# A change to a kernel

A Trainium2 kernel in Tile. Each change is traced through the code before it is run; then its result is given, and at the end why.

## The inputs

From the reference program:

~~~python
D_MODEL = 1024
BATCH = 1
SEQ = 1024
DEPTH = 1
N_NSA_HEADS = 8
NSA_KV_GROUPS = 2
NSA_HEAD_DIM = 64
CMP_LEN = 32
CMP_STRIDE = 16
CMP_HIDDEN = 256
SLC_BLOCK = 64
SLC_TOP_N = 16
WINDOW = 512
N_MLA_HEADS = 8
MLA_NOPE_DIM = 64
MLA_ROPE_DIM = 32
MLA_V_DIM = 64
MLA_Q_LORA = 256
MLA_KV_LORA = 128
ROPE_THETA = 10000.0
MIX_WIDTH = N_NSA_HEADS * NSA_HEAD_DIM + N_MLA_HEADS * MLA_V_DIM
D_FF = -(-8 * D_MODEL // (3 * 256)) * 256
D_PLE = 256
QBLK = 128
ALPHA = (2 * DEPTH) ** 0.25
BETA = (8 * DEPTH) ** -0.25
LN_EPS = 1e-5
RMS_EPS = 1e-6
NEG_INF = -1e30
FORCE_SCORE = 1e6
NSA_KV_W = NSA_KV_GROUPS * NSA_HEAD_DIM
IN_SPLITS = (N_NSA_HEADS * NSA_HEAD_DIM, NSA_KV_W, NSA_KV_W, NSA_KV_W, NSA_KV_W, NSA_KV_W, NSA_KV_W,
             3 * N_NSA_HEADS, MLA_Q_LORA, MLA_KV_LORA, MLA_ROPE_DIM)
D_IN = sum(IN_SPLITS)
kernel_name = 'hybrid_nsa_mla_deepnorm_block'
_first_inputs = setup_inputs
_narrow_inputs = setup_inputs
~~~

The reference program's inputs, by name, type and shape:

~~~text
x: float32 [1, 1024, 1024]
p: float32 [1, 1, 1024, 256]
w_in: float32 [1, 1024, 1720]
w_ck1: float32 [1, 2048, 256]
w_ck2: float32 [1, 256, 64]
pos_ck: float32 [1, 32, 64]
w_cv1: float32 [1, 2048, 256]
w_cv2: float32 [1, 256, 64]
pos_cv: float32 [1, 32, 64]
mla_q_norm: float32 [1, 256]
w_uq: float32 [1, 256, 768]
mla_kv_norm: float32 [1, 128]
w_ukv: float32 [1, 128, 1024]
w_out: float32 [1, 1024, 1024]
ln1_g: float32 [1, 1024]
ln1_b: float32 [1, 1024]
w_up: float32 [1, 1024, 5632]
w_down: float32 [1, 2816, 1024]
ln2_g: float32 [1, 1024]
ln2_b: float32 [1, 1024]
w_ple_gate: float32 [1, 1024, 1024]
w_ple: float32 [1, 256, 1024]
ln3_g: float32 [1, 1024]
ln3_b: float32 [1, 1024]
~~~

## The kernel

This version passes the check below. Parts that the changes do not touch are left out, as marked.

~~~python
import math
import numpy as np
import concourse.bass as bass
import concourse.tile as tile
from concourse import mybir
F32 = mybir.dt.float32
F32R = mybir.dt.float32r
AF = mybir.ActivationFunctionType
OP = mybir.AluOpType
PSUM = bass.MemoryType.PSUM
T = 1024
D = 1024
KT = D // 128
NB = T // 128
DH = 64
NCMP = 63
CSTEP = 16
HID = 256
WIN = 512
FF = 2816
NF = FF // 128
QL = 256
HM = 8
QKD = 96
ALPHA = 2.0 ** 0.25
LN_EPS = 1e-5
RMS_EPS = 1e-6
BIG = 1e33
LOWEST = 1e30
GELU_C = math.sqrt(2.0 / math.pi)
SLOTS = 43
HALVES = 8
PVLAG = 1
LAG = 1
SLOT = 64 + T
def f(ap):
    return ap.bitcast(F32)
def build(tc, A, out, dbg=None, stop=None):
    with tc.tile_pool(name="sb", bufs=1) as sb, tc.tile_pool(name="ps", bufs=1, space=PSUM) as ps_, tc.manual_schedule():
        body(tc, sb, ps_, A, out, dbg, stop)
def body(tc, sb, ps_, A, out, dbg, stop):
    nc = tc.nc
    pe, act, dve, pool = nc.tensor, nc.scalar, nc.vector, nc.gpsimd
    def dump(name, ap):
        if dbg is not None and name in dbg:
            nc.sync.dma_start(dbg[name], f(ap) if ap.dtype == F32R else ap)
    def slot(dt=F32, n=SLOT):
        return sb.tile([128, SLOT], dt, name="b", tag="b", bufs=SLOTS)[:, :n]
    def hslot(dt=F32, n=512):
        return sb.tile([128, 512], dt, name="h", tag="h", bufs=HALVES)[:, :n]
    def small(shape, tag, bufs, dt=F32):
        return sb.tile(shape, dt, name=tag, tag=tag, bufs=bufs)
    def bank():
        return ps_.tile([128, 512], F32, name="p", tag="p", bufs=8)
    def hi_lo(h, l, x, eng="act"):
        if eng == "act":
            act.activation(h, x, AF.Copy)
        else:
            pool.tensor_scalar(h, x, 1.0, 1.0, op0=OP.mult, op1=OP.mult)
        dve.tensor_sub(l, x, f(h))
    def mm3(ps, ah, al, bh, bl, start, stop):
        pe.matmul(ps, ah, bh, start=start, stop=False)
        pe.matmul(ps, ah, bl, start=False, stop=False)
        pe.matmul(ps, al, bh, start=False, stop=stop)
    def load_small(name, shape):
        t = sb.tile(shape, F32, name=name)
        nc.sync.dma_start(t, A[name])
        return t
    items = []
    for k in range(0, KT, 2):
        items += [(("x", k), A["xT"][k], T, "act"),
                  (("B", k), A["wB"][:, k:k + 2, :].rearrange("p k n -> p (k n)"), 768, "pool"),
                  (("x", k + 1), A["xT"][k + 1], T, "act")]
    for k in range(0, KT, 2):
        items.append((("A", k), A["wA"][:, k:k + 2, :].rearrange("p k n -> p (k n)"), 624, "pool"))
    def proj_item(ct):
        items.append((("T", ct), A["wT"][ct].rearrange("p k n -> p (k n)"), 1024, "pool"))
# ... lines 78 to 83 left out
    for nm in ("k", "v"):
        items.append(((nm, "2"), A[f"wc{nm}2"].rearrange("p k n -> p (k n)"), 256, "pool"))
    for ct in (5, 0, 1, 2, 3):
        proj_item(ct)
    for k in range(2):
        items.append((("uq", k), A["wuq"][:, k, :], 768, "pool"))
    items.append((("ukv", 0), A["wukv"], 1024, "pool"))
    for k in range(KT):
        items.append((("out", k), A["wout"][k], D, "pool"))
    for i in range(NF):
        items += [(("up", i, j), A["wup"][i, :, j, :], D, "pool") for j in range(2)]
        if i % 2 and i > 1:
            items[-1:-1] = [(("down", i - 3 + j), A["wdown"][i - 3 + j], D, "pool") for j in range(2)]
    items += [(("down", NF - 2 + j), A["wdown"][NF - 2 + j], D, "pool") for j in range(2)]
    for k in range(2):
        items.append((("p", k), A["pT"][k], T, "pool"))
        items.append((("ple", k), A["wple"][k], D, "pool"))
    for k in range(KT):
        items.append((("gate", k), A["wgate"][k], D, "pool"))
    where = {it[0]: i for i, it in enumerate(items)}
    assert len(where) == len(items)
    raw, parts = {}, {}
    at = {"dma": 0, "split": 0}
    def fetch(to):
        while at["dma"] < min(to, len(items)):
            key, src, n, eng = items[at["dma"]]
            raw[key] = slot(n=n)
            step = n if key[0] != "x" else 512
            for c in range(0, n, step):
                nc.sync.dma_start(raw[key][:, c:c + step], src[:, c:c + step])
            at["dma"] += 1
    def split(to):
        fetch(to)
        while at["split"] < min(to, len(items)):
            key, src, n, eng = items[at["split"]]
            r = raw.pop(key)
            h, l = slot(F32R, n), slot(F32R, n)
            step = n if key[0] != "x" else 512
            for c in range(0, n, step):
                hi_lo(h[:, c:c + step], l[:, c:c + step], r[:, c:c + step], eng)
            parts[key] = (h, l)
            at["split"] += 1
    def get(key, ahead=1, dma=3):
        i = where[key] + 1
        split(i + ahead)
        fetch(i + dma)
        return parts.pop(key)
    fetch(6)
    ident = sb.tile([128, 128], F32, name="ident")
    half = sb.tile([128, 1], F32, name="half")
    gate = sb.tile([128, NB, 24], F32, name="gate")
    kpe = sb.tile([128, NB, 32], F32, name="kpe")
    rstd = sb.tile([128, 2, NB, 2], F32, name="rstd")
    dve.memset(half, -0.5)
    X = {}
    def natural(tag, n, evac, first):
        banks = [bank() for _ in range(NB)]
        for kk in range(0, KT, 2):
            if first:
                X[kk] = get(("x", kk), 3, 9)
                X[kk + 1] = get(("x", kk + 1), 3, 9)
            wh, wl = get((tag, kk))
            for k in (kk, kk + 1):
                c = slice((k - kk) * n, (k - kk + 1) * n)
                for tb in range(NB):
                    ts = slice(tb * 128, tb * 128 + 128)
                    mm3(banks[tb][:, :n], X[k][0][:, ts], X[k][1][:, ts], wh[:, c], wl[:, c],
                        k == 0, k == KT - 1)
                    if k == KT - 1:
                        evac(tb, banks[tb])
    lat = [slot(n=768).rearrange("p (t n) -> p t n", t=2) for _ in range(NB // 2)]
    def evac_b(tb, ps):
        t = lat[tb // 2][:, tb % 2, :]
        if tb % 2:
            act.activation(t, ps[:, :384], AF.Copy)
        else:
            dve.tensor_copy(t, ps[:, :384])
    natural("B", 384, evac_b, True)
    nc.sync.dma_start(ident, A["ident"])
    cs = load_small("cs", [128, NB, 64])
    def rms():
        for tb in range(NB):
            sq = hslot(n=QL)
            t = lat[tb // 2][:, tb % 2, :]
            act.activation(sq, t[:, :QL], AF.Square, scale=1.0 / 16.0, accum_out=rstd[:, 0, tb, 0:1])
            act.activation(sq[:, :128], t[:, QL:], AF.Square, accum_out=rstd[:, 0, tb, 1:2])
        dve.tensor_scalar(rstd[:, 0, :, 0], rstd[:, 0, :, 0], 1.0, RMS_EPS, op0=OP.mult, op1=OP.add)
        dve.tensor_scalar(rstd[:, 0, :, 1], rstd[:, 0, :, 1], 1.0 / 128, RMS_EPS, op0=OP.mult, op1=OP.add)
        pool.tensor_tensor(rstd[:, 1, :, :], rstd[:, 0, :, :],
                           half.rearrange("p (a b) -> p a b", a=1).to_broadcast([128, NB, 2]), op=OP.pow)
    VV = [[slot(F32R, T).rearrange("p (t a d) -> p t a d", t=NB, a=2) for g in range(2)] for br in range(2)]
    def evac_a(tb, ps):
        for br in range(2):
            for g in range(2):
                v = ps[:, br * 128 + g * 64:br * 128 + g * 64 + 64]
                h, l = VV[br][g][:, tb, 0, :], VV[br][g][:, tb, 1, :]
                act.activation(h, v, AF.Copy)
                dve.tensor_sub(l, v, f(h))
        g = gate[:, tb, :]
        act.activation(g, ps[:, 288:312], AF.Exp, scale=-1.0)
        t = hslot(n=64).rearrange("p (a d) -> p a d", a=2)
        dve.tensor_mul(t[:, 0, :], ps[:, 256:288], cs[:, tb, :32])
        dve.tensor_mul(t[:, 1, :16], ps[:, 272:288], cs[:, tb, 32:48])
        dve.tensor_mul(t[:, 1, 16:], ps[:, 256:272], cs[:, tb, 48:])
        dve.tensor_add(kpe[:, tb, :], t[:, 0, :], t[:, 1, :])
        dve.tensor_scalar(g, g, 1.0, None, op0=OP.add)
        dve.reciprocal(g, g)
    natural("A", 312, evac_a, False)
    rms()
    QS = [None] * 8
    KS = [[None, None], [None, None]]
    KW = [[None, None], [None, None]]
    KC2 = [None, None]
    def evac_q(ct, hf, ps):
        ts = slice(hf * 512, hf * 512 + 512)
        for o in (0, 1):
            h = 2 * ct + o
            if hf == 0:
                QS[h] = slot(F32R, T)
            sc = -0.125 * 2.0 ** (h + 1)
            r = slice(64 * o, 64 * o + 64)
            r2 = slice(64 - 64 * o, 128 - 64 * o)
            act.activation(QS[h][r, ts], ps[r, :], AF.Copy, scale=sc)
            dve.scalar_tensor_tensor(QS[h][r2, ts], ps[r, :], sc, f(QS[h][r, ts]),
                                     op0=OP.mult, op1=OP.subtract)
    def evac_k(K, off):
        def go(ct, hf, ps):
            ts = slice(off + hf * 512, off + hf * 512 + 512)
            for g in (0, 1):
                if hf == 0:
                    K[g] = [slot(F32R, off + T), slot(F32R, off + T)]
                r = slice(64 * g, 64 * g + 64)
                r2 = slice(64 - 64 * g, 128 - 64 * g)
                h, l = K[g]
                act.activation(h[r, ts], ps[r, :], AF.Copy)
                dve.tensor_sub(l[r, ts], ps[r, :], f(h[r, ts]))
                act.activation(h[r2, ts], ps[r, :], AF.Copy)
                dve.tensor_sub(l[r2, ts], ps[r, :], f(h[r, ts]))
        return go
    def evac_c(i):
        def go(ct, hf, ps):
            if hf == 0:
                KC2[i] = slot(n=T).rearrange("p (g u) -> p g u", g=2)
            us = slice(hf * 256, hf * 256 + 256)
            for g in (0, 1):
                src = ps[64 * g:64 * g + 64, :].rearrange("p (u two) -> p two u", two=2)
                for par in (0, 1):
                    dst = KC2[i][64 * par:64 * par + 64, g, us]
                    if par:
                        dve.tensor_copy(dst, src[:, par, :])
                    else:
                        act.activation(dst, src[:, par, :], AF.Copy)
        return go
    def proj_t(ct, evac):
        wh, wl = get(("T", ct))
        for hf in range(2):
            ps = bank()
            ts = slice(hf * 512, hf * 512 + 512)
            for k in range(KT):
                c = slice(k * 128, k * 128 + 128)
                mm3(ps, wh[:, c], wl[:, c], X[k][0][:, ts], X[k][1][:, ts], k == 0, k == KT - 1)
            evac(ct, hf, ps)
    N2 = 2 * NCMP
    cpos = [load_small(n, [128, CSTEP]) for n in ("posk", "posv")]
    VC = sb.tile([64, 2, 2, DH], F32R, name="VC")
# ... lines 249 to 262 left out
    def comp_mm(i):
        ph = [bank(), bank()]
# ... lines 265 to 277 left out
        return ph
    def comp_act(ph):
        gl, hh, hl = slot(n=256), slot(F32R, 256), slot(F32R, 256)
        gl4 = gl.rearrange("p (m g c) -> p m g c", m=2, g=2)
# ... lines 282 to 300 left out
    hv = comp_act(phv)
    proj_t(4, evac_k(KS, 64))
    (hh, hl), (w2h, w2l) = hk, get(("k", "2"))
    pk = bank()
    for m in range(2):
        s = slice(m * 128, m * 128 + 128)
        mm3(pk[:, :128], w2h[:, s], w2l[:, s], hh[:, s], hl[:, s], m == 0, m == 1)
    for g in range(2):
        act.activation(KS[g][0][:, :64], pk[:, g * 64:g * 64 + 64], AF.Copy)
        dve.tensor_sub(KS[g][1][:, :64], pk[:, g * 64:g * 64 + 64], f(KS[g][0][:, :64]))
    (hh, hl), (w2h, w2l) = hv, get(("v", "2"))
    pv = bank()
    for g in range(2):
        for m in range(2):
            a = slice(m * 128 + g * 64, m * 128 + g * 64 + 64)
            b = slice(m * 128, m * 128 + 64)
            mm3(pv[:64, g * 64:g * 64 + 64], hh[:, a], hl[:, a], w2h[:, b], w2l[:, b], m == 0, m == 1)
    for g in range(2):
        act.activation(VC[:, g, 0, :], pv[:64, g * 64:g * 64 + 64], AF.Copy)
        dve.tensor_sub(VC[:, g, 1, :], pv[:64, g * 64:g * 64 + 64], f(VC[:, g, 0, :]))
    proj_t(5, evac_k(KW, 0))
    Ds = slot(n=T)
    nc.sync.dma_start(Ds, A["Ds"])
    Dw = load_small("Dw", [128, 128])
    Dc = load_small("Dc", [128, 120])
    for ct in range(4):
        proj_t(ct, evac_q)
    X.clear()
    MX = {}
    def mix_tile(part, tb):
        if (part, tb // 2) not in MX:
            MX[part, tb // 2] = slot(n=T).rearrange("p (t k q) -> p t k q", t=2, k=4)
        return MX[part, tb // 2][:, tb % 2]
    def scores(W, n, terms, segs, st):
        nch = -(-n // 512)
        step = (-(-n // nch) + 1) // 2 * 2
        seen = set()
        for c in range(nch):
            a0, a1 = c * step, min(n, (c + 1) * step)
            ps = bank()
            for i, (q, k) in enumerate(terms):
                pe.matmul(ps[:, :a1 - a0], q, k[:, a0:a1], start=i == 0, stop=i == len(terms) - 1)
            for (c0, c1, bias, scale, m) in segs:
                b0, b1 = max(a0, c0), min(a1, c1)
                if b0 >= b1:
                    continue
                init = st[:, m:m + 1] if m in seen else LOWEST
                seen.add(m)
                dve.tensor_tensor_reduce(out=W[:, b0:b1], in0=ps[:, b0 - a0:b1 - a0],
                                         in1=bias[:, b0 - c0:b1 - c0], op0=OP.add, op1=OP.min,
                                         scale=scale, scalar=init, accum_out=st[:, m:m + 1])
    class Unit:
        def __init__(self, n, segs, gates, guard, qk):
            self.n, self.segs, self.gates, self.guard, self._qk = n, segs, gates, guard, qk
        def qk(self):
            self.st = small([128, 6], "st", 24)
            self.W = slot(n=self.n)
            self._qk(self)
        def ex(self):
            k, st = len(self.segs), self.st
            for m, (c0, c1) in enumerate(self.segs):
                act.activation(self.W[:, c0:c1], self.W[:, c0:c1], AF.Exp, bias=st[:, m:m + 1], scale=-1.0,
                               accum_out=st[:, k + m:k + m + 1])
        def sm(self):
            k, st = len(self.segs), self.st
            if self.guard:
                dve.tensor_scalar(st[:, k:k + 1], st[:, k:k + 1], 1e-30, None, op0=OP.max)
            dve.reciprocal(st[:, 2 * k:3 * k], st[:, k:2 * k])
            for m, (c0, c1) in enumerate(self.segs):
                pool.tensor_scalar(self.W[:, c0:c1], self.W[:, c0:c1], st[:, 2 * k + m:2 * k + m + 1],
                                   self.gates[m], op0=OP.mult, op1=OP.mult)
    def nsa_unit(g, hh, qb, br):
        h = 4 * g + hh
        slope = 2.0 ** -(h + 1)
        k0 = max(0, qb - 4)
        n = 64 + 128 * (qb + 1) if br == 0 else 128 * (qb + 1 - k0)
        gt = gate[:, qb, 3 * h:3 * h + 3]
        def qk(u):
            q = QS[h][:, qb * 128:qb * 128 + 128]
            if br == 0:
                scores(u.W, n, [(q, KS[g][0]), (q, KS[g][1])],
                       [(0, 64, Dc[:, 56 - 8 * qb:120 - 8 * qb], slope, 0),
                        (64, n, Ds[:, T - 128 * (qb + 1):], slope, 1)], u.st)
            elif qb < 4:
                scores(u.W, n, [(q, KW[g][0]), (q, KW[g][1])],
                       [(0, n, Ds[:, T - n:], slope, 0)], u.st)
            else:
                scores(u.W, n, [(q, KW[g][0][:, k0 * 128:]), (q, KW[g][1][:, k0 * 128:])],
                       [(0, 128, Dw, slope, 0), (128, n, Ds[:, T - n + 128:], slope, 0)], u.st)
        if br == 0:
            return Unit(n, [(0, 64), (64, n)], [gt[:, 0:1], gt[:, 1:2]], qb == 0, qk)
        return Unit(n, [(0, n)], [gt[:, 2:3]], False, qk)
    class Group:
        def __init__(self, units, steps, first, fin):
            self.units, self.steps, self.first, self.fin = units, steps, first, fin
    state = {}
    held = []
    def tr(G, s):
        col, rows, u0, v = G.steps[s]
        pt = bank()
        th, tl = hslot(F32R), hslot(F32R)
        for i in range(u0, 4):
            pe.transpose(pt[:rows, i * 128:i * 128 + 128], G.units[i].W[:, col:col + rows], ident)
        c = slice(u0 * 128, 512)
        act.activation(th[:rows, c], pt[:rows, c], AF.Copy)
        dve.tensor_sub(tl[:rows, c], pt[:rows, c], f(th[:rows, c]))
        held.append((G, s, th, tl))
    def pvm():
        G, s, th, tl = held.pop(0)
# ... lines 410 to 423 left out
    def slices(G, nsl):
        n = len(G.steps)
        def sl(a, b):
            def go():
                for s in range(a, b):
                    tr(G, s)
                    while len(held) > PVLAG:
                        pvm()
            return go
        cut = [round(i * n / nsl) for i in range(nsl + 1)]
        return [sl(a, b) for a, b in zip(cut[:-1], cut[1:])]
    def fold(ps):
        t = hslot()[:64, :]
        act.activation(t, ps[64:128, :], AF.Copy)
        return t
    def nsa_fin(g, qb):
        def go(ps):
            t = fold(ps)
            pv4 = ps[:64, :].rearrange("p (a b q) -> p b a q", a=2, b=2)
            t4 = t.rearrange("p (a b q) -> p b a q", a=2, b=2)
            M = mix_tile(0, qb)
            for o in range(2):
                dve.tensor_add(M[64 * o:64 * o + 64, 2 * g:2 * g + 2, :], pv4[:, o], t4[:, o])
        return go
    def mla_fin(h, q0):
        def go(ps):
            t = fold(ps)
            r = slice(64 * (h % 2), 64 * (h % 2) + 64)
            for i in range(0, 4, 2):
                mix_tile(1, q0 + i)
                c = slice(i * 128, i * 128 + 256)
                dve.tensor_add(MX[1, (q0 + i) // 2][r, :, h // 2, :],
                               ps[:64, c].rearrange("p (t q) -> p t q", t=2),
                               t[:, c].rearrange("p (t q) -> p t q", t=2))
        return go
    M = {}
    SC = QKD ** -0.5
    def lat_weights():
        M["wuq"] = [get(("uq", k), 0, 2 - k) for k in range(2)]
        M["gq"] = load_small("gq", [128, 2])
        M["gkv"] = load_small("gkv", [128, 1])
        M["cT"] = (slot(F32R, T), slot(F32R, T))
    def lat_a(tb):
        def go():
            t = lat[tb // 2][:, tb % 2, :]
            pool.tensor_scalar(t[:, :QL], t[:, :QL], rstd[:, 1, tb, 0:1], 1.0, op0=OP.mult, op1=OP.mult)
            pool.tensor_scalar(t[:, QL:], t[:, QL:], rstd[:, 1, tb, 1:2], 1.0, op0=OP.mult, op1=OP.mult)
        return go
    def lat_b(tb):
        def go():
            t = lat[tb // 2][:, tb % 2, :]
            ts = slice(tb * 128, tb * 128 + 128)
            pt = bank()
            for k in range(3):
                pe.transpose(pt[:, k * 128:k * 128 + 128], t[:, k * 128:k * 128 + 128], ident)
            qh, ql = [hslot(F32R, 256).rearrange("p (k n) -> p k n", k=2) for _ in range(2)]
            ch, cl = M["cT"]
            for (h, l, p, g) in ((qh[:, 0, :], ql[:, 0, :], pt[:, :128], M["gq"][:, 0:1]),
                                 (qh[:, 1, :], ql[:, 1, :], pt[:, 128:256], M["gq"][:, 1:2]),
                                 (ch[:, ts], cl[:, ts], pt[:, 256:384], M["gkv"][:, 0:1])):
                act.activation(h, p, AF.Copy, scale=g)
                dve.scalar_tensor_tensor(l, p, g, f(h), op0=OP.mult, op1=OP.subtract)
            M["qc", tb] = qh, ql
        return go
    def lat_c(tb):
        def go():
            qh, ql = M.pop(("qc", tb))
            c4 = cs[:, tb, :].rearrange("p (o d) -> p o d", o=1)
            for i in range(2):
                if tb % 2 == 0:
                    M["qn", i, tb // 2] = slot(n=768).rearrange("p (t h d) -> p t h d", t=2, h=4)
                qn = M["qn", i, tb // 2][:, tb % 2]
                pq = bank()
                for k in range(2):
                    wh, wl = M["wuq"][k]
                    c = slice(i * 384, i * 384 + 384)
                    mm3(pq[:, :384], qh[:, k, :], ql[:, k, :], wh[:, c], wl[:, c], k == 0, k == 1)
                act.activation(qn.rearrange("p h d -> p (h d)"), pq[:, :384], AF.Copy, scale=-SC)
                t = hslot(n=256).rearrange("p (a h d) -> p a h d", a=2, h=4)
                dve.tensor_mul(t[:, 0, :, :], qn[:, :, 64:], c4[:, :, :32].to_broadcast([128, 4, 32]))
                dve.tensor_mul(t[:, 1, :, :16], qn[:, :, 80:], c4[:, :, 32:48].to_broadcast([128, 4, 16]))
                dve.tensor_mul(t[:, 1, :, 16:], qn[:, :, 64:80], c4[:, :, 48:].to_broadcast([128, 4, 16]))
                dve.tensor_add(qn[:, :, 64:], t[:, 0, :, :], t[:, 1, :, :])
            if tb == NB - 1:
                M.pop("wuq")
                lat.clear()
        return go
    def lat_pe():
        M["wkv"] = get(("ukv", 0), 0, 0)
        M["tri"] = slot(n=WIN + 128)
        nc.sync.dma_start(M["tri"], A["tri"])
        M["k"] = [(slot(F32R, T), slot(F32R, T)) for _ in range(2)]
        for hf in range(2):
            pt = bank()
            for i in range(4):
                pe.transpose(pt[:32, i * 128:i * 128 + 128], kpe[:, 4 * hf + i, :], ident)
            ts = slice(hf * 512, hf * 512 + 512)
            (h0, l0), (h1, l1) = M["k"]
            act.activation(h0[64:96, ts], pt[:32, :], AF.Copy)
            dve.tensor_sub(l0[64:96, ts], pt[:32, :], f(h0[64:96, ts]))
            act.activation(h1[64:96, ts], pt[:32, :], AF.Copy)
            dve.tensor_sub(l1[64:96, ts], pt[:32, :], f(h0[64:96, ts]))
    def lat_v(b, tb):
        def go():
            if tb % 2 == 0:
                M["v", b, tb // 2] = slot(F32R, T).rearrange("p (t h a d) -> p t h a d", t=2, h=4, a=2)
            V = M["v", b, tb // 2]
            ts = slice(tb * 128, tb * 128 + 128)
            c = slice(512 + b * 256, 768 + b * 256)
            (wh, wl), (ch, cl) = M["wkv"], M["cT"]
            p = bank()
            mm3(p[:, :256], ch[:, ts], cl[:, ts], wh[:, c], wl[:, c], True, True)
            p4 = p[:, :256].rearrange("p (h d) -> p h d", h=4)
            act.activation(V[:, tb % 2, :, 0, :], p4, AF.Copy)
            dve.tensor_sub(V[:, tb % 2, :, 1, :], p4, f(V[:, tb % 2, :, 0, :]))
        return go
    def lat_k(h):
        def go():
            (wh, wl), (ch, cl) = M["wkv"], M["cT"]
            c = slice(h * 64, h * 64 + 64)
            kh, kl = M["k"][h % 2]
            for hf in range(2):
                ts = slice(hf * 512, hf * 512 + 512)
                p = bank()
                mm3(p[:64, :], wh[:, c], wl[:, c], ch[:, ts], cl[:, ts], True, True)
                act.activation(kh[:64, ts], p[:64, :], AF.Copy)
                dve.tensor_sub(kl[:64, ts], p[:64, :], f(kh[:64, ts]))
        return go
    def lat_q(h):
        def go():
            M["q", h] = (slot(F32R, T), slot(F32R, T))
            qh, ql = M["q", h]
            for hf in range(2):
                p = bank()
                for i in range(4):
                    tb = 4 * hf + i
                    pe.transpose(p[:QKD, i * 128:i * 128 + 128],
                                 M["qn", h // 4, tb // 2][:, tb % 2, h % 4, :], ident)
                ts = slice(hf * 512, hf * 512 + 512)
                act.activation(qh[:QKD, ts], p[:QKD, :], AF.Copy)
                dve.tensor_sub(ql[:QKD, ts], p[:QKD, :], f(qh[:QKD, ts]))
        return go
    def mla_unit(h, qb):
        n = 128 * (qb + 1)
        def qk(u):
            (qh, ql), (kh, kl) = M["q", h], M["k"][h % 2]
            qs = slice(qb * 128, qb * 128 + 128)
            terms = [(qh[:QKD, qs], kh[:QKD, :]), (ql[:QKD, qs], kh[:QKD, :]), (qh[:QKD, qs], kl[:QKD, :])]
            tri = M["tri"]
            segs = []
            if n > 512:
                segs.append((0, n - 512, tri[:, :n - 512], 1.0, 0))
            w = min(n, 512)
            segs.append((n - w, n, tri[:, WIN + 128 - w:], 1.0, 0))
            scores(u.W, n, terms, segs, u.st)
        return Unit(n, [(0, n)], [1.0], False, qk)
    def pipeline(groups, hooks):
        pend = []
        t = 0
        prev = None
        for gi, G in enumerate(groups):
            for i, u in enumerate(G.units):
                u.qk()
                if prev is not None:
                    prev.sm()
                for hk in hooks.get((gi, i), []):
                    hk()
                while pend and pend[0][0] <= t:
                    pend.pop(0)[1]()
                u.ex()
                prev = u
                t += 1
            for k, s in enumerate(slices(G, 4)):
                pend.append((t + LAG + k, s))
        prev.sm()
        while pend:
            pend.pop(0)[1]()
        while held:
            pvm()
    groups = []
    for g in range(2):
        for qb in range(NB):
            for br in range(2):
                units = [nsa_unit(g, hh, qb, br) for hh in range(4)]
                def val(br, g, kb):
                    return lambda: VV[br][g][:, kb, :, :].rearrange("p a d -> p (a d)")
                if br == 0:
                    steps = [(64 + 128 * kb, 128, 0, val(0, g, kb)) for kb in range(qb + 1)]
                    steps.append((0, 64, 0, lambda g=g: VC[:, g, :, :].rearrange("p a d -> p (a d)")))
                    groups.append(Group(units, steps, True, None))
                else:
                    k0 = max(0, qb - 4)
                    steps = [(128 * (kb - k0), 128, 0, val(1, g, kb)) for kb in range(k0, qb + 1)]
                    groups.append(Group(units, steps, False, nsa_fin(g, qb)))
    hooks = {}
    def hook(gi, i, fn):
        hooks.setdefault((gi, i), []).append(fn)
    def lv(h, kb):
        return lambda: M["v", h // 4, kb // 2][:, kb % 2, h % 4, :, :].rearrange("p a d -> p (a d)")
    NG = len(groups)
    hook(16, 0, lat_weights)
    for tb in range(NB):
        hook(17 + tb, 0, lat_a(tb))
        hook(17 + tb, 2, lat_b(tb))
        hook(18 + tb, 0, lat_c(tb))
    hook(27, 0, lat_pe)
    hook(29, 0, lat_k(0))
    hook(30, 0, lat_q(0))
    for tb in range(NB):
        hook(NG + tb // 4, tb % 4, lat_v(0, tb))
        hook(NG + 6 + tb // 4, tb % 4, lat_v(1, tb))
    for h in range(HM):
        if h:
            hook(NG + 2 * h - 1, 0, lat_k(h))
            hook(NG + 2 * h - 1, 2, lat_q(h))
        for q0 in (0, 4):
            steps = [(kb * 128, 128, max(0, kb - q0), lv(h, kb)) for kb in range(q0 + 4)]
            groups.append(Group([mla_unit(h, q0 + i) for i in range(4)], steps, True, mla_fin(h, q0)))
    if stop == 1:
        groups = groups[:NG]
    pipeline(groups, hooks)
    M.clear()
    if stop == 1 or stop == 2:
        for part in range(stop):
            for tb in range(NB):
                dump(f"MX{part}{tb}", mix_tile(part, tb))
        return
    def layer_norm(x, gb):
        g, b = gb
        s = small([128, 16], "ls", 4)
        for i in range(2):
            dve.bn_stats(s[:, 6 * i:6 * i + 6], x[:, i * 512:i * 512 + 512])
        dve.bn_aggr(s[:, 12:14], s[:, :12])
        dve.tensor_scalar(s[:, 14:15], s[:, 13:14], LN_EPS, None, op0=OP.add)
        pool.tensor_tensor(s[:, 15:16], s[:, 14:15], half, op=OP.pow)
        dve.tensor_scalar(x, x, s[:, 12:13], s[:, 15:16], op0=OP.subtract, op1=OP.mult)
        dve.tensor_mul(x, x, g)
        dve.tensor_add(x, x, b)
    def load_ln(i):
        r = []
        for n in (f"ln{i}_g", f"ln{i}_b"):
            t = slot(n=D)
            a = A[n]
            nc.sync.dma_start(t, bass.AP(tensor=a.tensor, offset=a.offset, ap=[[0, 128], [1, D]]))
            r.append(t)
        return r
    ln = load_ln(1)
    WO = [get(("out", k), 0, 2) for k in range(KT)]
    acc = [None] * NB
    X1, XR, MH = {}, {}, {}
    def out_load(tb):
        XR[tb] = slot(n=D)
        nc.sync.dma_start(XR[tb], A["x"][tb * 128:tb * 128 + 128, :])
    def out_split(tb):
        mh, ml = slot(F32R, T), slot(F32R, T)
        for part in range(2):
            c = slice(part * 512, part * 512 + 512)
            hi_lo(mh[:, c], ml[:, c], mix_tile(part, tb).rearrange("p k q -> p (k q)"))
        MH[tb] = mh, ml
    def out_proj(tb):
        mh, ml = MH.pop(tb)
        xr = XR.pop(tb)
        acc[tb] = slot(n=D)
        for c in range(2):
            p = bank()
            cs_ = slice(c * 512, c * 512 + 512)
            for k in range(KT):
                ks = slice(k * 128, k * 128 + 128)
                mm3(p, mh[:, ks], ml[:, ks], WO[k][0][:, cs_], WO[k][1][:, cs_], k == 0, k == KT - 1)
            dve.scalar_tensor_tensor(acc[tb][:, cs_], xr[:, cs_], ALPHA, p, op0=OP.mult, op1=OP.add)
        layer_norm(acc[tb], ln)
    def tr_x1(tb):
# ... lines 696 to 699 left out
        for b in range(2):
            p = bank()
            for i in range(4):
                k = 4 * b + i
                pe.transpose(p[:, i * 128:i * 128 + 128], acc[tb][:, k * 128:k * 128 + 128], ident)
            for j in range(2):
                h, l = [a[:, :, q * 128:q * 128 + 128] for a in X1[hf, 2 * b + j]]
                src = p[:, j * 256:j * 256 + 256].rearrange("p (k t) -> p k t", k=2)
                act.activation(h, src, AF.Copy)
                dve.tensor_sub(l, src, f(h))
    out_load(0)
    out_load(1)
    out_split(0)
    for tb in range(NB):
        if tb + 2 < NB:
            out_load(tb + 2)
        if tb + 1 < NB:
            out_split(tb + 1)
        out_proj(tb)
        if 2 <= tb < 6:
            tr_x1(tb - 2)
    WO = None
    if stop == 3:
        for tb in range(NB):
            dump(f"X1{tb}", acc[tb])
        return
    H = {}
    def ffn_up(i, between=None):
        hh, hl = slot(F32R, T), slot(F32R, T)
        p = {}
        m = {}
        w = [None, None]
        order = [(0, 0), (0, 1), (1, 0), (1, 1)] if between is None else [(0, 0), (1, 0), (0, 1), (1, 1)]
        for n, (j, hf) in enumerate(order):
            if w[j] is None:
                w[j] = get(("up", i, j))
            p[j, hf] = bank()
            for k in range(KT):
                xh, xl = [a[:, k % 2, :] for a in X1[hf, k // 2]]
                c = slice(k * 128, k * 128 + 128)
                mm3(p[j, hf], w[j][0][:, c], w[j][1][:, c], xh, xl, k == 0, k == KT - 1)
            ts = slice(hf * 512, hf * 512 + 512)
            if j == 0:
                m[hf] = hslot()
                act.activation(m[hf], p[j, hf], AF.Silu)
            else:
                dve.tensor_mul(m[hf], m[hf], p[j, hf])
                hi_lo(hh[:, ts], hl[:, ts], m[hf], "act")
            if between is not None and n < 2:
                between(n)
        H[i] = (hh, hl)
    def ffn_down(fs, after):
        wd = {i: get(("down", i)) for i in fs}
        for tb in range(NB):
# ... lines 754 to 779 left out
    def after2(tb):
        layer_norm(acc[tb], ln2)
    def tr_x2(tb):
        h, l = slot(F32R, T), slot(F32R, T)
        for b in range(2):
            p = bank()
            for i in range(4):
                k = 4 * b + i
                pe.transpose(p[:, i * 128:i * 128 + 128], acc[tb][:, k * 128:k * 128 + 128], ident)
            c = slice(b * 512, b * 512 + 512)
            act.activation(h[:, c], p, AF.Copy)
            dve.tensor_sub(l[:, c], p, f(h[:, c]))
        X2[tb] = (h, l)
    def ple(tb):
        ts = slice(tb * 128, tb * 128 + 128)
        xh, xl = X2.pop(tb)
        for c in range(2):
            cs_ = slice(c * 512, c * 512 + 512)
            g = bank()
            for k in range(KT):
                ks = slice(k * 128, k * 128 + 128)
                mm3(g, xh[:, ks], xl[:, ks], WG[k][0][:, cs_], WG[k][1][:, cs_], k == 0, k == KT - 1)
            p = bank()
            for k in range(2):
                mm3(p, PT[k][0][:, ts], PT[k][1][:, ts], WP[k][0][:, cs_], WP[k][1][:, cs_], k == 0, k == 1)
            m = hslot()
            act.activation(m, g, AF.Sigmoid)
            dve.tensor_mul(m, m, p)
            dve.scalar_tensor_tensor(acc[tb][:, cs_], acc[tb][:, cs_], ALPHA, m, op0=OP.mult, op1=OP.add)
        layer_norm(acc[tb], ln3)
        nc.sync.dma_start(out[tb * 128:tb * 128 + 128, :], acc[tb])
    ffn_down([NF - 2, NF - 1], after2)
    PT, WP = [None] * 2, [None] * 2
# ... lines 813 to 815 left out
    WG = [get(("gate", k)) for k in range(KT)]
    tr_x2(0)
    tr_x2(1)
    for tb in range(NB):
        ple(tb)
        if tb + 2 < NB:
            tr_x2(tb + 2)
def consts():
    o = {"ident": np.eye(128, dtype=np.float32)}
    inv = (np.float32(10000.0) ** (-np.arange(16, dtype=np.float32) / np.float32(16))).astype(np.float32)
    ang = (np.arange(T, dtype=np.float32)[:, None] * inv[None, :]).astype(np.float64)
    co, si = np.cos(ang).astype(np.float32), np.sin(ang).astype(np.float32)
    cs = np.concatenate([co, co, -si, si], -1)
    o["cs"] = np.ascontiguousarray(cs.reshape(NB, 128, 64).transpose(1, 0, 2))
    i = np.arange(128)[:, None]
    d = i + 896 - np.arange(T)[None, :]
    o["Ds"] = np.where(d >= 0, d, BIG).astype(np.float32)
    d = i + WIN - np.arange(WIN + 128)[None, :]
    o["Dw"] = np.where(d < WIN, d, BIG).astype(np.float32)[:, :128]
    o["tri"] = np.where(d >= 0, 0.0, BIG).astype(np.float32)
    d = i + 896 - 31 - 16 * np.arange(120)[None, :]
    o["Dc"] = np.where(d >= 0, d, BIG).astype(np.float32)
    return o
def layouts(I):
    c = np.ascontiguousarray
    x, w = I["x"][0], I["w_in"][0]
    o = {}
    o["x"] = c(x)
    o["xT"] = c(x.T.reshape(KT, 128, T))
    wk = w.reshape(KT, 128, -1)
    off = [0, 512, 640, 768, 896, 1024, 1152, 1280, 1304, 1560, 1688, 1720]
    q, kc, vc, ks, vs, kw, vw, gl, cq, ckv, kpe = [wk[:, :, a:b] for a, b in zip(off[:-1], off[1:])]
    o["wT"] = c(np.stack([q[:, :, i * 128:i * 128 + 128] for i in range(4)] + [ks, kw, kc, vc]).transpose(0, 2, 1, 3))
    o["wA"] = c(np.concatenate([vs, vw, kpe, gl], -1).transpose(1, 0, 2))
    o["wB"] = c(np.concatenate([cq, ckv], -1).transpose(1, 0, 2))
    for n, m in (("posk", "pos_ck"), ("posv", "pos_cv")):
        o[n] = c(I[m][0].reshape(CSTEP, 128).T)
# ... lines 853 to 873 left out
def kernel(**inputs):
    import concourse.bacc as bacc
    from concourse.bass_utils import run_bass_kernel_spmd
    arrays = layouts({k: np.asarray(v) for k, v in inputs.items()})
    nc = bacc.Bacc("TRN2", target_bir_lowering=False, num_devices=1)
    A = {n: nc.dram_tensor("in_" + n, a.shape, mybir.dt.from_np(a.dtype), kind="ExternalInput").ap()
         for n, a in arrays.items()}
    out = nc.dram_tensor("out", (T, D), F32, kind="ExternalOutput").ap()
    with tile.TileContext(nc) as tc:
        build(tc, A, out)
    r = run_bass_kernel_spmd(nc, [{"in_" + n: a for n, a in arrays.items()}], core_ids=[0])
    return r.results[0]["out"].reshape(1, T, D)
~~~

## The check

Each version is built for the chip and then run in the instruction-level simulator with its race detector on. The run must end, and the outputs must be finite and agree with the reference within bounds. A version can fail by a data race, a semaphore race, a deadlock, NaN or inf, wrong values, a read of memory that it has not written, or a refusal by the build. The simulator fills memory that was never written with NaN and refuses most reads of bytes that still belong to an earlier tile. Tile gives a tile its slot at its first write; tiles of one tag take their slots in the order in which the code first writes them, while other ready work may be reordered; a deadlock over slots is found when the kernel is built. The race detector takes semaphore waits and drains, with what follows from them, as order. Queue order serves between TensorE's matmuls and transposes, except in the row-tile case below; on another engine it does not order a compute instruction's write after an earlier compute instruction's read, whatever the distance. It also counts as data races, when nothing orders them, two engines on one PSUM bank and 32-partition quadrant, reads included; two matmuls from different row tiles of one tiling mode into one bank and quadrant; and two Pool instructions in which different Q7 cores both read or both write the same 16 partitions, the cores being counted from each operand's start partition. A wait on an engine's compute instruction covers its earlier compute instructions. Most reads of SBUF or PSUM bytes last written under another tensor's name are refused, padding included.

## Change 1, to the kernel above

~~~diff
--- before.py
+++ after.py
@@ -30,15 +30,15 @@
 GELU_C = math.sqrt(2.0 / math.pi)
 SLOTS = 43
 HALVES = 8
-PVLAG = 1
-LAG = 1
+PVLAG = 2
+LAGS = (2, 2, 2)
 SLOT = 64 + T
 def f(ap):
     return ap.bitcast(F32)
 def build(tc, A, out, dbg=None, stop=None):
-    with tc.tile_pool(name="sb", bufs=1) as sb, tc.tile_pool(name="ps", bufs=1, space=PSUM) as ps_, tc.manual_schedule():
-        body(tc, sb, ps_, A, out, dbg, stop)
-def body(tc, sb, ps_, A, out, dbg, stop):
+    with tc.tile_pool(name="sb", bufs=1) as sb, tc.manual_schedule():
+        body(tc, sb, A, out, dbg, stop)
+def body(tc, sb, A, out, dbg, stop):
     nc = tc.nc
     pe, act, dve, pool = nc.tensor, nc.scalar, nc.vector, nc.gpsimd
     def dump(name, ap):
@@ -50,8 +50,17 @@
         return sb.tile([128, 512], dt, name="h", tag="h", bufs=HALVES)[:, :n]
     def small(shape, tag, bufs, dt=F32):
         return sb.tile(shape, dt, name=tag, tag=tag, bufs=bufs)
+    psum = {}
+    def banks_of(n):
+        if psum:
+            psum["pool"].release()
+            psum.clear()
+        if n:
+            psum["pool"] = tc.alloc_tile_pool(name="ps", bufs=1, space=PSUM, reuse_waits="tile")
+            psum["n"] = n
     def bank():
-        return ps_.tile([128, 512], F32, name="p", tag="p", bufs=8)
+        return psum["pool"].tile([128, 512], F32, name="p", tag="p", bufs=psum["n"])
+    banks_of(8)
     def hi_lo(h, l, x, eng="act"):
         if eng == "act":
             act.activation(h, x, AF.Copy)
@@ -103,9 +112,9 @@
     where = {it[0]: i for i, it in enumerate(items)}
     assert len(where) == len(items)
     raw, parts = {}, {}
-    at = {"dma": 0, "split": 0}
+    at = {"dma": 0, "split": 0, "limit": where[("uq", 0)]}
     def fetch(to):
-        while at["dma"] < min(to, len(items)):
+        while at["dma"] < min(to, at["limit"]):
             key, src, n, eng = items[at["dma"]]
             raw[key] = slot(n=n)
             step = n if key[0] != "x" else 512
@@ -114,7 +123,7 @@
             at["dma"] += 1
     def split(to):
         fetch(to)
-        while at["split"] < min(to, len(items)):
+        while at["split"] < min(to, at["limit"]):
             key, src, n, eng = items[at["split"]]
             r = raw.pop(key)
             h, l = slot(F32R, n), slot(F32R, n)
@@ -171,25 +180,26 @@
         dve.tensor_scalar(rstd[:, 0, :, 1], rstd[:, 0, :, 1], 1.0 / 128, RMS_EPS, op0=OP.mult, op1=OP.add)
         pool.tensor_tensor(rstd[:, 1, :, :], rstd[:, 0, :, :],
                            half.rearrange("p (a b) -> p a b", a=1).to_broadcast([128, NB, 2]), op=OP.pow)
-    VV = [[slot(F32R, T).rearrange("p (t a d) -> p t a d", t=NB, a=2) for g in range(2)] for br in range(2)]
+    VV = [[slot(F32R, T).rearrange("p (t b a d) -> p t b a d", t=4, b=2, a=2) for _ in range(2)] for g in range(2)]
+    kg = hslot().rearrange("p (t n) -> p t n", t=NB)
     def evac_a(tb, ps):
-        for br in range(2):
-            for g in range(2):
-                v = ps[:, br * 128 + g * 64:br * 128 + g * 64 + 64]
-                h, l = VV[br][g][:, tb, 0, :], VV[br][g][:, tb, 1, :]
-                act.activation(h, v, AF.Copy)
-                dve.tensor_sub(l, v, f(h))
-        g = gate[:, tb, :]
-        act.activation(g, ps[:, 288:312], AF.Exp, scale=-1.0)
-        t = hslot(n=64).rearrange("p (a d) -> p a d", a=2)
-        dve.tensor_mul(t[:, 0, :], ps[:, 256:288], cs[:, tb, :32])
-        dve.tensor_mul(t[:, 1, :16], ps[:, 272:288], cs[:, tb, 32:48])
-        dve.tensor_mul(t[:, 1, 16:], ps[:, 256:272], cs[:, tb, 48:])
-        dve.tensor_add(kpe[:, tb, :], t[:, 0, :], t[:, 1, :])
-        dve.tensor_scalar(g, g, 1.0, None, op0=OP.add)
-        dve.reciprocal(g, g)
+        v = ps[:, :256].rearrange("p (b g d) -> p b g d", b=2, g=2)
+        V = [VV[g][tb // 4][:, tb % 4] for g in range(2)]
+        for g in range(2):
+            act.activation(V[g][:, :, 0, :], v[:, :, g, :], AF.Copy)
+        act.activation(kg[:, tb, :56], ps[:, 256:312], AF.Copy)
+        for g in range(2):
+            dve.tensor_sub(V[g][:, :, 1, :], v[:, :, g, :], f(V[g][:, :, 0, :]))
     natural("A", 312, evac_a, False)
-    rms()
+    def gates_rope():
+        act.activation(gate, kg[:, :, 32:56], AF.Exp, scale=-1.0)
+        t = hslot().rearrange("p (a t d) -> p a t d", a=2, t=NB)
+        dve.tensor_mul(t[:, 0, :, :], kg[:, :, :32], cs[:, :, :32])
+        dve.tensor_mul(t[:, 1, :, :16], kg[:, :, 16:32], cs[:, :, 32:48])
+        dve.tensor_mul(t[:, 1, :, 16:], kg[:, :, :16], cs[:, :, 48:])
+        dve.tensor_add(kpe, t[:, 0, :, :], t[:, 1, :, :])
+        dve.tensor_scalar(gate, gate, 1.0, None, op0=OP.add)
+        dve.reciprocal(gate, gate)
     QS = [None] * 8
     KS = [[None, None], [None, None]]
     KW = [[None, None], [None, None]]
@@ -319,36 +329,51 @@
         act.activation(VC[:, g, 0, :], pv[:64, g * 64:g * 64 + 64], AF.Copy)
         dve.tensor_sub(VC[:, g, 1, :], pv[:64, g * 64:g * 64 + 64], f(VC[:, g, 0, :]))
     proj_t(5, evac_k(KW, 0))
+    gates_rope()
+    rms()
     Ds = slot(n=T)
     nc.sync.dma_start(Ds, A["Ds"])
-    Dw = load_small("Dw", [128, 128])
+    Dw = slot(n=WIN + 128)
+    nc.sync.dma_start(Dw, A["Dw"])
     Dc = load_small("Dc", [128, 120])
     for ct in range(4):
         proj_t(ct, evac_q)
     X.clear()
+    banks_of(4)
     MX = {}
     def mix_tile(part, tb):
         if (part, tb // 2) not in MX:
             MX[part, tb // 2] = slot(n=T).rearrange("p (t k q) -> p t k q", t=2, k=4)
         return MX[part, tb // 2][:, tb % 2]
-    def scores(W, n, terms, segs, st):
-        nch = -(-n // 512)
-        step = (-(-n // nch) + 1) // 2 * 2
-        seen = set()
+    def fused(W, ps, bias, scale, m):
+        dve.tensor_tensor_reduce(out=W, in0=ps, in1=bias, op0=OP.add, op1=OP.min, scale=scale, scalar=LOWEST,
+                                 accum_out=m)
+    def qk_mm(ps, terms, c0, c1):
+        for i, (q, k) in enumerate(terms):
+            pe.matmul(ps, q, k[:, c0:c1], start=i == 0, stop=i == len(terms) - 1)
+    def scores(W, n, terms, head, bias, scale, st, hbias=None):
+        S = psum["pool"].tile([128, 2, 512], F32, name="s", tag="s", bufs=2)
+        nch = 1 if head + n <= 512 else 2
+        w = n // nch
+        if head + w > 512:
+            pc = bank()
+            qk_mm(pc[:, :head], terms, 0, head)
+            ph, off = pc[:, :head], 0
+        else:
+            ph, off = S[:, 0, :head], head
         for c in range(nch):
-            a0, a1 = c * step, min(n, (c + 1) * step)
-            ps = bank()
-            for i, (q, k) in enumerate(terms):
-                pe.matmul(ps[:, :a1 - a0], q, k[:, a0:a1], start=i == 0, stop=i == len(terms) - 1)
-            for (c0, c1, bias, scale, m) in segs:
-                b0, b1 = max(a0, c0), min(a1, c1)
-                if b0 >= b1:
-                    continue
-                init = st[:, m:m + 1] if m in seen else LOWEST
-                seen.add(m)
-                dve.tensor_tensor_reduce(out=W[:, b0:b1], in0=ps[:, b0 - a0:b1 - a0],
-                                         in1=bias[:, b0 - c0:b1 - c0], op0=OP.add, op1=OP.min,
-                                         scale=scale, scalar=init, accum_out=st[:, m:m + 1])
+            if c == 0 and off:
+                qk_mm(S[:, 0, :off + w], terms, 0, head + w)
+            else:
+                qk_mm(S[:, c, off:off + w], terms, head + c * w, head + c * w + w)
+        if head:
+            fused(W[:, :head], ph, hbias, scale, st[:, 0:1])
+        m = st[:, 1:2] if head else st[:, 0:1]
+        if nch == 1:
+            fused(W[:, head:head + n], S[:, 0, off:off + w], bias, scale, m)
+        else:
+            fused(W[:, head:head + n].rearrange("p (c w) -> p c w", c=2), S[:, :, off:off + w],
+                  bias.rearrange("p (c w) -> p c w", c=2), scale, m)
     class Unit:
         def __init__(self, n, segs, gates, guard, qk):
             self.n, self.segs, self.gates, self.guard, self._qk = n, segs, gates, guard, qk
@@ -378,15 +403,11 @@
         def qk(u):
             q = QS[h][:, qb * 128:qb * 128 + 128]
             if br == 0:
-                scores(u.W, n, [(q, KS[g][0]), (q, KS[g][1])],
-                       [(0, 64, Dc[:, 56 - 8 * qb:120 - 8 * qb], slope, 0),
-                        (64, n, Ds[:, T - 128 * (qb + 1):], slope, 1)], u.st)
-            elif qb < 4:
-                scores(u.W, n, [(q, KW[g][0]), (q, KW[g][1])],
-                       [(0, n, Ds[:, T - n:], slope, 0)], u.st)
+                scores(u.W, n - 64, [(q, KS[g][0]), (q, KS[g][1])], 64, Ds[:, T - 128 * (qb + 1):], slope, u.st,
+                       Dc[:, 56 - 8 * qb:120 - 8 * qb])
             else:
-                scores(u.W, n, [(q, KW[g][0][:, k0 * 128:]), (q, KW[g][1][:, k0 * 128:])],
-                       [(0, 128, Dw, slope, 0), (128, n, Ds[:, T - n + 128:], slope, 0)], u.st)
+                scores(u.W, n, [(q, KW[g][0][:, k0 * 128:]), (q, KW[g][1][:, k0 * 128:])], 0,
+                       Dw[:, WIN + 128 - n:], slope, u.st)
         if br == 0:
             return Unit(n, [(0, 64), (64, n)], [gt[:, 0:1], gt[:, 1:2]], qb == 0, qk)
         return Unit(n, [(0, n)], [gt[:, 2:3]], False, qk)
@@ -459,6 +480,7 @@
     M = {}
     SC = QKD ** -0.5
     def lat_weights():
+        at["limit"] = where[("ukv", 0)]
         M["wuq"] = [get(("uq", k), 0, 2 - k) for k in range(2)]
         M["gq"] = load_small("gq", [128, 2])
         M["gkv"] = load_small("gkv", [128, 1])
@@ -509,9 +531,8 @@
                 lat.clear()
         return go
     def lat_pe():
+        at["limit"] = where[("out", 0)]
         M["wkv"] = get(("ukv", 0), 0, 0)
-        M["tri"] = slot(n=WIN + 128)
-        nc.sync.dma_start(M["tri"], A["tri"])
         M["k"] = [(slot(F32R, T), slot(F32R, T)) for _ in range(2)]
         for hf in range(2):
             pt = bank()
@@ -523,6 +544,9 @@
             dve.tensor_sub(l0[64:96, ts], pt[:32, :], f(h0[64:96, ts]))
             act.activation(h1[64:96, ts], pt[:32, :], AF.Copy)
             dve.tensor_sub(l1[64:96, ts], pt[:32, :], f(h0[64:96, ts]))
+    def lat_tri():
+        M["tri"] = slot(n=T)
+        nc.sync.dma_start(M["tri"], A["tri"])
     def lat_v(b, tb):
         def go():
             if tb % 2 == 0:
@@ -569,13 +593,7 @@
             (qh, ql), (kh, kl) = M["q", h], M["k"][h % 2]
             qs = slice(qb * 128, qb * 128 + 128)
             terms = [(qh[:QKD, qs], kh[:QKD, :]), (ql[:QKD, qs], kh[:QKD, :]), (qh[:QKD, qs], kl[:QKD, :])]
-            tri = M["tri"]
-            segs = []
-            if n > 512:
-                segs.append((0, n - 512, tri[:, :n - 512], 1.0, 0))
-            w = min(n, 512)
-            segs.append((n - w, n, tri[:, WIN + 128 - w:], 1.0, 0))
-            scores(u.W, n, terms, segs, u.st)
+            scores(u.W, n, terms, 0, M["tri"][:, T - n:], 1.0, u.st)
         return Unit(n, [(0, n)], [1.0], False, qk)
     def pipeline(groups, hooks):
         pend = []
@@ -594,7 +612,7 @@
                 prev = u
                 t += 1
             for k, s in enumerate(slices(G, 4)):
-                pend.append((t + LAG + k, s))
+                pend.append((t + LAGS[gi // 16] + k, s))
         prev.sm()
         while pend:
             pend.pop(0)[1]()
@@ -606,7 +624,7 @@
             for br in range(2):
                 units = [nsa_unit(g, hh, qb, br) for hh in range(4)]
                 def val(br, g, kb):
-                    return lambda: VV[br][g][:, kb, :, :].rearrange("p a d -> p (a d)")
+                    return lambda: VV[g][kb // 4][:, kb % 4, br, :, :].rearrange("p a d -> p (a d)")
                 if br == 0:
                     steps = [(64 + 128 * kb, 128, 0, val(0, g, kb)) for kb in range(qb + 1)]
                     steps.append((0, 64, 0, lambda g=g: VC[:, g, :, :].rearrange("p a d -> p (a d)")))
@@ -628,6 +646,7 @@
         hook(18 + tb, 0, lat_c(tb))
     hook(27, 0, lat_pe)
     hook(29, 0, lat_k(0))
+    hook(31, 1, lat_tri)
     hook(30, 0, lat_q(0))
     for tb in range(NB):
         hook(NG + tb // 4, tb % 4, lat_v(0, tb))
@@ -643,10 +662,12 @@
         groups = groups[:NG]
     pipeline(groups, hooks)
     M.clear()
+    banks_of(8)
     if stop == 1 or stop == 2:
         for part in range(stop):
             for tb in range(NB):
                 dump(f"MX{part}{tb}", mix_tile(part, tb))
+        banks_of(0)
         return
     def layer_norm(x, gb):
         g, b = gb
@@ -667,6 +688,7 @@
             nc.sync.dma_start(t, bass.AP(tensor=a.tensor, offset=a.offset, ap=[[0, 128], [1, D]]))
             r.append(t)
         return r
+    at["limit"] = len(items)
     ln = load_ln(1)
     WO = [get(("out", k), 0, 2) for k in range(KT)]
     acc = [None] * NB
@@ -722,6 +744,7 @@
     if stop == 3:
         for tb in range(NB):
             dump(f"X1{tb}", acc[tb])
+        banks_of(0)
         return
     H = {}
     def ffn_up(i, between=None):
@@ -820,6 +843,7 @@
         ple(tb)
         if tb + 2 < NB:
             tr_x2(tb + 2)
+    banks_of(0)
 def consts():
     o = {"ident": np.eye(128, dtype=np.float32)}
     inv = (np.float32(10000.0) ** (-np.arange(16, dtype=np.float32) / np.float32(16))).astype(np.float32)
@@ -831,7 +855,8 @@
     d = i + 896 - np.arange(T)[None, :]
     o["Ds"] = np.where(d >= 0, d, BIG).astype(np.float32)
     d = i + WIN - np.arange(WIN + 128)[None, :]
-    o["Dw"] = np.where(d < WIN, d, BIG).astype(np.float32)[:, :128]
+    o["Dw"] = np.where((d >= 0) & (d < WIN), d, BIG).astype(np.float32)
+    d = i + 896 - np.arange(T)[None, :]
     o["tri"] = np.where(d >= 0, 0.0, BIG).astype(np.float32)
     d = i + 896 - 31 - 16 * np.arange(120)[None, :]
     o["Dc"] = np.where(d >= 0, d, BIG).astype(np.float32)
~~~

### Trace

1. The diff, hunk by hunk.
 - Constants: PVLAG 1 to 2, LAG to LAGS (2, 2, 2).
 - PSUM: one pool of 8 "p" banks becomes a pool released and reallocated by `banks_of(8)`, `(4)`, `(8)`, `(0)`; a new tag "s" of [128, 2, 512], bufs 2.
 - `at["limit"]`: caps DMA and split prefetch, raised in `lat_weights`, `lat_pe` and before `load_ln`.
 - VV regrouped as VV[g][half]; new h-tile `kg`; `gates_rope` added; `rms()` moved after proj_t(5).
 - Dw becomes a "b" slot of 640 columns; tri widens to 1024 and moves to hook (31, 1).
 - `scores` rewritten around S, `fused` and an optional bank `pc`; callers changed.
 - `val` indexing, LAGS indexing, and the consts Dw and tri.

2. PSUM space. While `banks_of(4)` holds, "p" takes 4 × 2 KiB and "s" takes 2 × 4 KiB, 16 KiB in all, which is the 8 banks the Trainium skill's PSUM page gives. Each matmul goes to `S[:, c, ...]` or `pc`, so it stays in one bank. S is used only between the second and third calls, where `psum["n"]` is 4. `reuse_waits="tile"` asks that reused banks wait per tile; the early returns and the end call `banks_of(0)`.

3. `scores`, br 0, head 64. For n = 128 to 384, nch = 1 and one matmul group writes S[:, 0, :64+n]. For n = 512, w = 256: bank 0 gets columns 0:320, bank 1 gets 64:320 from keys 320:576. For n = 896, w = 448 and 64 + 448 = 512 fits. For n = 1024, w = 512 and 576 > 512, so the head goes to `pc`, off = 0, and the chunks read keys 64:576 and 576:1088, which is the KS width. Each `fused` reads only written columns; with nch = 2 the last one reads S[:, :, off:off+w], all written. In the MLA and window cases head = 0; n = 640 gives w = 320. No unwritten byte is read.

4. Is the three-dimensional `fused` legal? It has one PSUM input, one SBUF input and an SBUF output, with two free dimensions each. The limit of one PSUM tensor input is kept, and reading several PSUM banks with one instruction is allowed on trn2. The minimum over both chunks goes to one accumulator column instead of being chained by `init`; same value.

5. Masks. Window: column 640−n+c of Dw gives d = i + n − 128 − c, the query-key distance, for k0 = max(0, qb−4). The host now masks d < 0 as well as d ≥ 512. For qb < 4 the greatest d is 511, so nothing is lost. tri: column 1024−n+c gives the same d, and `d` is recomputed with 896 before it. Each row of the window and tri masks keeps d = 0, so no softmax row of theirs is empty. DMA widths match: 640 and 1024.

6. V and gates. `ps[:, :256]` as (b g d) matches vs, vw, each two groups of 64. V[g][:, :, 0, :] is [128, 2, 64]. `val` reads VV[g][kb//4][:, kb%4, br], which has b = br. `kg` keeps 56 of 64 columns; 0:32 is kpe and 32:56 is gates, as wA concatenates them. `gates_rope` reads only those 56. t is 2·8·32 = 512. gate and kpe are written there before the pipeline reads them.

7. Do ACT and DVE meet on one bank in `evac_a`? `dve.tensor_sub` for g = 0 needs only the first ACT copy, while ACT still reads the bank for g = 1 and kg. Tile serializes two engines on one bank of one tensor, so reader pairs get a wait. The same holds for S, where DVE starts after the matmuls of the bank it reads.

8. Prefetch limit. `get(("uq", 0), 0, 2)` clips at ("ukv", 0), which lies two items later; both uq items are split. `lat_pe` opens exactly ukv. "out" opens after the pipeline. No `parts.pop` meets an absent key.

9. h slots, 8. At `tr`, two pairs may already be held (4), a new pair makes 6, and `M["qc", tb]` adds 2 from lat_b to lat_c: 8. `fold` then needs a slot, but it follows a `pvm` whose pair is freed by PE. lat_c's t sees 4 + 2 + 1. kg is one long-lived tile until gates_rope; the use of h slots inside the omitted comp lines cannot be seen. The printed lines fit.

10. b slots, the closest place. At unit t the slices of a group ending at t run at t+2 to t+5, so up to 10 W live instead of 9. During group 30: VV 2, QS 4, KS 2, KW 2, Ds and Dw 2, MX 4 make 16; cT 2, qn 8, wkv 2, k 4, q 2 make 18. At t = 120 there are 9 W: 43. At t = 121, `u.qk()` wants a 44th, while W112 to W115 are read until the last slice of group 28, later in the code. Does this lock?

11. Follow the wait. The first write of W121 is DVE's `fused`. It waits for PE's transposes of steps 6 and 7 of group 28. PE first does the matmuls into S and `pc` (n = 1024 here), then tr(6), pvm(4), tr(7), pvm(5). S needs fused(119) only. th and tl of steps 4 and 5 were made at t = 120, before the blocked DVE instruction. "p" banks: the accumulator, pc, pt6 and pt7, exactly 4. The transposes write pt6 and pt7 without waiting for a DVE evacuation. So PE reaches the releases and no cycle exists. pvm's body is partly unseen; `fold` takes a single bank as its result, consistent with one accumulator.

12. Does the base kernel already rest on such releases? At proj_t(3) it had X 16, lat 4, VV 4, KS 4, KW 4, Ds 1, QS 6 before the heads 6 and 7, plus the T3 weights 2, uq0's split 2 and raw tiles for uq1 and ukv 2: 45 before QS[6]. The passing code needs PE's later matmuls to free slots. So a slot released by later code on another engine is accepted where that engine reaches the release without the blocked one. Here at proj_t(3), X 16 + 16 + Ds, Dw 2 + QS 6 + T3 2 = 42; QS[7] waits for T3 or X after PE's second half, and 8 banks are available. No cycle.

13. Other peaks. lat_c(6), group 24: 16 + lat 1 + wuq 4 + cT 2 + qn 8 + W 10 = 41. After unit 123, KS and Ds go, so group 31 has at most 31 + 10, plus tri, 42. MLA at t = 145: MX 8, qn 8, k 4, q 2, v 4, wkv 2, cT 2, tri 1 and W 7 make 38; at t = 142 q is 4 and W also 7. The st tag holds 24 against about 2 live.

14. Remaining order. LAGS is indexed by gi//16 with 48 groups, 0 to 2. The first slice of a group runs at t+2, after its last `sm` at t. tri is written at (31, 1), before MLA reads it at group 32. `rms` precedes lat_a at group 17. SBUF space falls by the removed small Dw.

15. Weighing. No wrong index, unwritten read or cycle was found. The riskiest new access is the first write of W121 with 43 slots full; it closes on `col, rows, u0, v = G.steps[s]` followed by `pt = bank()` and the transposes, which need no later DVE work. The narrow margin of 4 banks there, and the pool reallocation, leave some doubt of a slot deadlock at build. The forecast is a pass.

Verdict before the run: it passes the check (chance of passing: 77 in 100).

### Result

The version passed the check.

## Why change 1 passed

A near version deadlocked:

~~~text
DeadlockException: Deadlock detected!
Tile b_4880 (needed by I-4887, InstTensorTensor from kernel.py::585) is waiting for a slot of tag 'b' (without tag= or offset=, a tile's tag is its name) of pool 'sb' (bufs=43); all of that tag's slots are held by b_1171, b_1172, b_1287, b_1288, b_1361, b_1363, b_1530, b_1533, b_1596, b_1599, b_1858, b_2177, b_2597, b_3095, b_3150, b_3151, b_3375, b_3389, b_3594, b_3608, b_3822, b_3836, b_4078, b_4092, b_412, b_413, b_4472, b_4473, b_4476, b_4478, b_4479, b_4480, b_4481, b_4617, b_4641, b_4677, b_4702, b_4727, b_4773, b_4795, b_4832, b_4866, b_4879.
[cut]
~~~

From that version to this one:

~~~diff
--- before.py
+++ after.py
@@ -32,5 +32,5 @@
 HALVES = 8
 PVLAG = 2
-LAG = 2
+LAGS = (2, 2, 2)
 SLOT = 64 + T
 def f(ap):
@@ -113,7 +113,7 @@
     assert len(where) == len(items)
     raw, parts = {}, {}
-    at = {"dma": 0, "split": 0}
+    at = {"dma": 0, "split": 0, "limit": where[("uq", 0)]}
     def fetch(to):
-        while at["dma"] < min(to, len(items)):
+        while at["dma"] < min(to, at["limit"]):
             key, src, n, eng = items[at["dma"]]
             raw[key] = slot(n=n)
@@ -124,5 +124,5 @@
     def split(to):
         fetch(to)
-        while at["split"] < min(to, len(items)):
+        while at["split"] < min(to, at["limit"]):
             key, src, n, eng = items[at["split"]]
             r = raw.pop(key)
@@ -481,4 +481,5 @@
     SC = QKD ** -0.5
     def lat_weights():
+        at["limit"] = where[("ukv", 0)]
         M["wuq"] = [get(("uq", k), 0, 2 - k) for k in range(2)]
         M["gq"] = load_small("gq", [128, 2])
@@ -531,7 +532,6 @@
         return go
     def lat_pe():
+        at["limit"] = where[("out", 0)]
         M["wkv"] = get(("ukv", 0), 0, 0)
-        M["tri"] = slot(n=T)
-        nc.sync.dma_start(M["tri"], A["tri"])
         M["k"] = [(slot(F32R, T), slot(F32R, T)) for _ in range(2)]
         for hf in range(2):
@@ -545,4 +545,7 @@
             act.activation(h1[64:96, ts], pt[:32, :], AF.Copy)
             dve.tensor_sub(l1[64:96, ts], pt[:32, :], f(h0[64:96, ts]))
+    def lat_tri():
+        M["tri"] = slot(n=T)
+        nc.sync.dma_start(M["tri"], A["tri"])
     def lat_v(b, tb):
         def go():
@@ -610,5 +613,5 @@
                 t += 1
             for k, s in enumerate(slices(G, 4)):
-                pend.append((t + LAG + k, s))
+                pend.append((t + LAGS[gi // 16] + k, s))
         prev.sm()
         while pend:
@@ -644,4 +647,5 @@
     hook(27, 0, lat_pe)
     hook(29, 0, lat_k(0))
+    hook(31, 1, lat_tri)
     hook(30, 0, lat_q(0))
     for tb in range(NB):
@@ -685,4 +689,5 @@
             r.append(t)
         return r
+    at["limit"] = len(items)
     ln = load_ln(1)
     WO = [get(("out", k), 0, 2) for k in range(KT)]
~~~

Slots of tag "b" are the tight resource. When `hook(30, 0, lat_q(0))` runs, these are live: VV 2, QS 4, KS 2, KW 2, Ds and Dw 2, MX 4, cT 2, qn 8, wkv 2, k 4 and nine W, 41 in all. `M["q", h] = (slot(F32R, T), slot(F32R, T))` makes 43, exactly `SLOTS`.

The near version wrote `M["tri"]` in `lat_pe`, at group 27, and held 42 before the pair. Its 43 holders fit that count: b_4476 is likely tri, b_4879 qh, and b_4880 ql, whose first write is the `dve.tensor_sub` into ql. DVE stops there. W112 to W115 are freed only by the last slice of group 28, at t = 121. Before it, PE needs banks that DVE must evacuate: the accumulator, two `lat_q` banks and one transpose bank fill all four (likely; the message does not name this part).

`hook(31, 1, lat_tri)` keeps it right: tri comes after KS[1] and Ds have had their last use. The `at["limit"]` lines free nothing at this point, since all the holders are accounted for without prefetched weights. The rule comes from the check and the message.

On a chip. No chip run of this version is shown, and a pass in the simulator leaves that open.

The trace in hindsight. The forecast was right. Step 10 decided it: its 16 + 18 + 9 = 43 at t = 120 omits tri, and step 13 adds tri only in group 31, for at most 42. Both counts recompute, and the message's 43 holders match with tri added and ql left waiting. 

Step 15 ranks "the first write of W121" riskiest; in this version that is indeed the request that must wait. The near version failed at ql of `lat_q(0)`, one slot earlier, which the trace counted without noting that moving tri made it fit. Steps 9 and 11 lean on the left-out `pvm` and comp lines. The result settles the doubts about four "p" banks, the pool reallocation and a 44th request at t = 121.

To carry over. When a prefetch, lag or long-lived tile changes in a kernel whose slots of one tag are nearly full, count the live tiles at each hook that allocates, and check whether the release it waits for needs the blocked engine first.
